# A change to a kernel

A Trainium2 kernel in Tile for eight cores. Each change is traced through the code before it is run; then its result is given, and at the end why.

## The inputs

From the reference program:

~~~python
D_MODEL = 1024
BATCH = 1
SEQ = 512
DEPTH = 1
HEAD_DIM = 64
MIX_WIDTH = D_MODEL
N_GROUPS = 4
GROUP_WIDTH = MIX_WIDTH // N_GROUPS
HEADS_PER_GROUP = GROUP_WIDTH // HEAD_DIM
FOX_HEADS = HEADS_PER_GROUP
MOBA_HEADS = HEADS_PER_GROUP
SB_HEADS = HEADS_PER_GROUP
SWA_HEADS = HEADS_PER_GROUP
SWA_KV_HEADS = SWA_HEADS // 2
SWA_KV_WIDTH = SWA_KV_HEADS * HEAD_DIM
QUERY_BLOCK = 128
MOBA_BLOCK = 256
MOBA_TOPK = 3
MOBA_QUERY_CHUNK = 32
SWA_WINDOW = 128
NUM_BUCKETS = 32
REL_MAX_DISTANCE = 1024
RMS_EPS = 1e-6
FORGET_BIAS_INIT = 2.0
NEG_INF = -1e30
ATTN_SCALE = HEAD_DIM ** -0.5
SPLIT_SIZES = (
    GROUP_WIDTH, GROUP_WIDTH, GROUP_WIDTH, FOX_HEADS, GROUP_WIDTH,
    GROUP_WIDTH, GROUP_WIDTH, GROUP_WIDTH, GROUP_WIDTH,
    GROUP_WIDTH, GROUP_WIDTH, GROUP_WIDTH, GROUP_WIDTH,
    GROUP_WIDTH, SWA_KV_WIDTH, SWA_KV_WIDTH, GROUP_WIDTH,
)
IN_WIDTH = sum(SPLIT_SIZES)
kernel_name = 'hybrid_fox_moba_stickbreak_swa_block'
_drawn_inputs = setup_float32
def setup_float32(seed: int = 0) -> dict:
    key = jax.random.key(0)
    ks = jax.random.split(key, 10)
    x = jax.random.normal(ks[0], (BATCH, SEQ, D_MODEL), jnp.float32)
    norm_gain = 1.0 + 0.02 * jax.random.normal(ks[1], (DEPTH, D_MODEL), jnp.float32)
    w_in = jax.random.normal(ks[2], (DEPTH, D_MODEL, IN_WIDTH), jnp.float32) * D_MODEL ** -0.5
    b_forget = FORGET_BIAS_INIT + 0.1 * jax.random.normal(ks[3], (DEPTH, FOX_HEADS), jnp.float32)
    fox_qk_gain = 1.0 + 0.02 * jax.random.normal(ks[4], (DEPTH, 2, HEAD_DIM), jnp.float32)
    moba_qk_gain = 1.0 + 0.02 * jax.random.normal(ks[5], (DEPTH, 2, HEAD_DIM), jnp.float32)
    swa_qk_gain = 1.0 + 0.02 * jax.random.normal(ks[6], (DEPTH, 2, HEAD_DIM), jnp.float32)
    sinks = 0.5 * jax.random.normal(ks[7], (DEPTH, SWA_HEADS), jnp.float32)
    w_out = jax.random.normal(ks[8], (DEPTH, MIX_WIDTH, D_MODEL), jnp.float32) * MIX_WIDTH ** -0.5
    rel_bias = 0.1 * jax.random.normal(ks[9], (NUM_BUCKETS, MOBA_HEADS + SWA_HEADS), jnp.float32)
    return {'x': x, 'norm_gain': norm_gain, 'w_in': w_in, 'b_forget': b_forget,
            'fox_qk_gain': fox_qk_gain, 'moba_qk_gain': moba_qk_gain, 'swa_qk_gain': swa_qk_gain,
            'sinks': sinks, 'w_out': w_out, 'rel_bias': rel_bias}
def setup_float32(seed=0):
    import zlib
    import numpy as np
    out = dict(_drawn_inputs(seed))
    spreads = {}
    factors = {'norm_gain': 6.858,
     'b_forget': 6.71,
     'fox_qk_gain': 8.0,
     'moba_qk_gain': 8.0,
     'swa_qk_gain': 8.0,
     'sinks': 8.0,
     'rel_bias': 8.0}
    for name, (base, spread) in spreads.items():
        noise = np.random.default_rng([zlib.crc32(name.encode()), seed]).standard_normal(out[name].shape)
        drawn = base * np.exp(spread * noise) if base else spread * noise
        out[name] = __import__('jax').numpy.asarray(drawn.astype(out[name].dtype))
    for name, factor in factors.items():
        out[name] = (out[name] * factor).astype(out[name].dtype)
    return out
def setup_inputs():
    return {k: jnp.asarray(v).astype(jnp.bfloat16) for k, v in setup_float32(0).items()}
~~~

## The kernel

This version passes the check below.

~~~python
import math
import numpy as np
import ml_dtypes
from concourse import mybir, bass
from concourse.libnrt import PhysicalAddress, get_dma_mask_from_physical, logical_to_physical_core_id
from concourse.kernels.custom_comms.operand import DstId, remote_transfer
BF = mybir.dt.bfloat16
F16 = mybir.dt.float16
F32 = mybir.dt.float32
AF = mybir.ActivationFunctionType
OP = mybir.AluOpType
AX = mybir.AxisListType
NEG = -1e30
EPS = 1e-6
def input_shard_spec():
    return {}
def rel_bucket(dist):
    d = np.maximum(dist, 0)
    ratio = np.log(np.maximum(d, 1).astype(np.float32) / np.float32(16)) / np.float32(math.log(64.0))
    large = np.minimum(16 + (ratio * np.float32(16)).astype(np.int32), 31)
    return np.where(d < 16, d, large)
def masks(me, dests, per):
    taken, out = 0, {}
    for pd in sorted(dests, key=lambda d: bin(get_dma_mask_from_physical(me, d)).count("1")):
        free = get_dma_mask_from_physical(me, pd) & ~taken
        mine = [e for e in range(16) if free >> e & 1][:per]
        assert len(mine) == per
        out[pd] = sum(1 << e for e in mine)
        taken |= out[pd]
    return out
def consts():
    p = np.arange(128)[:, None]
    f = np.arange(128)[None, :]
    ident = (p == f).astype(np.float32)
    anti = (p + f == 127).astype(np.float32)
    causal = np.where(f > p, NEG, 0.0)
    strict = np.where(f >= p, NEG, 0.0)
    upper = (p <= f).astype(np.float32)
    cb = np.concatenate([ident, anti, causal, strict, upper], 1).astype(ml_dtypes.bfloat16)
    oh = np.zeros((64, 2, 640), np.float32)
    for w in range(640):
        d = 511 - w
        oh[rel_bucket(np.array(d)) if d >= 0 else 32, 0, w] = 1.0 if d >= 0 else NEG
        ok = 0 <= d < 128
        oh[rel_bucket(np.array(d)) if ok else 32, 1, w] = 1.0 if ok else NEG
    return cb, oh.astype(ml_dtypes.bfloat16)
def kernel(tc, ins, outs):
    nc = tc.nc
    PE, ACT, DVE, POOL, SP = nc.tensor, nc.scalar, nc.vector, nc.gpsimd, nc.sync
    x, W, wout, out = ins["x"], ins["w_in"], ins["w_out"], outs[0]
    GROUPS = [list(range(8))]
    cb_np, oh_np = consts()
    cb_d = nc.inline_tensor(cb_np, name="cb_const")
    oh_d = nc.inline_tensor(oh_np, name="oh_const")
    nc_all = [mybir.EngineType.PE, mybir.EngineType.Activation, mybir.EngineType.DVE, mybir.EngineType.Pool, mybir.EngineType.SP]
    with tc.sbuf_pool(name="sb", bufs=1) as sb, tc.psum_pool(name="ps", bufs=1) as pp:
        def T(shape, dt, name):
            return sb.tile(shape, dt, name=name)
        banks = [pp.tile([128, 512], F32, name=f"bank{i}") for i in range(8)]
        rot = {"list": [3, 4, 5, 6], "n": 0}
        def PS(name, dt=F32, bank=None):
            if bank is None:
                bank = rot["list"][rot["n"] % len(rot["list"])]
                rot["n"] += 1
            ap = banks[bank][:]
            return ap if dt == F32 else ap.bitcast(dt)
        def rotate(*order):
            rot["list"], rot["n"] = list(order), 0
        yw = [T([128, 256], BF, f"y{w}") for w in range(2)]
        ya = [T([128, 8, 32], BF, f"ya{w}") for w in range(2)]
        oa = [T([128, 8, 256], BF, f"oa{w}") for w in range(2)]
        ow = [T([128, 256], BF, f"o{w}") for w in range(2)]
        def arms():
            for arm in tc.SwitchCoreId([mybir.EngineType.Pool], n=128):
                rank = arm.logical % 8
                ph = [logical_to_physical_core_id(arm.logical - rank + r, arm.node_id_4, trn_type="TRN2") for r in range(8)]
                yield arm.pa.phys, rank, ph
        def send(pd, m, sem, src, dst):
            pa = PhysicalAddress.from_phys(pd)
            return remote_transfer(dst_ids=[DstId(rid=pa.rid, pnc=pa.pnc)], dma_engine_mask=m, remote_sem=sem, src=src, dst=dst)
        with tc.manual_schedule(), tc.collective(replica_groups=GROUPS, shared_outs=[t[:] for t in ya + oa], sems=4) as cc:
            cb = T([128, 5, 128], BF, "cb")
            cbv = cb_d[:, :].rearrange("p (a b) -> p a b", a=5)
            xt = T([128, 4, 1024], BF, "xt")
            for t in range(4):
                (SP if t % 2 == 0 else ACT).dma_start(out=xt[:, t, :], in_=x[0, 128 * t:128 * t + 128, :])
                if t == 0:
                    ACT.dma_start(out=cb[:, 0, :], in_=cbv[:, 0, :])
            gn = T([128, 8], BF, "gn")
            oh = T([64, 640], BF, "oh")
            relx = T([64, 128], BF, "relx")
            gt = T([128, 128], BF, "gt")
            warm = T([128, 512], BF, "warm")
            DVE.memset(warm[:], 0.0)
            wp = PS("wp")
            for _ in range(6):
                PE.matmul(wp[:], lhsT=warm[:, 0:128], rhs=warm[:], start=True, stop=True)
            POOL.dma_start(out=gn[:], in_=ins["norm_gain"][0].rearrange("(p k) -> p k", p=128))
            DVE.memset(relx[:], 0.0)
            DVE.memset(relx[32:64, :], 1.0)
            DVE.memset(gt[:], 1.0)
            ACT.preload_act_table_set("natural_log_exp_and_others")
            pall = nc.partition_id()
            ty = pall >> 2
            h = pall & 3
            ty1 = nc.s_assert_within(ty, 0, 1, skip_runtime_bounds_check_because="core index is below 8")
            meanm = T([128, 128], BF, "meanm")
            meanq = T([128, 128], BF, "meanq")
            meank = T([128, 128], BF, "meank")
            onesb = T([128, 128], BF, "onesb")
            for z in (meanm, meanq, meank):
                DVE.memset(z[:], 0.0)
            DVE.memset(meanm[0:64, 0:64], 1.0 / 64)
            DVE.memset(meanm[64:128, 64:128], 1.0 / 64)
            DVE.memset(meanq[64:128, 0:64], 1.0 / 64)
            DVE.memset(meank[64:128, 64:128], 1.0 / 64)
            DVE.memset(onesb[:], 1.0)
            ones16 = T([128, 128], F16, "ones16")
            DVE.memset(ones16[:], 1.0)
            ones32 = T([128, 128], F32, "ones32")
            DVE.memset(ones32[:], 1.0)
            epsc = T([128, 1], F32, "epsc")
            DVE.memset(epsc[:], EPS)
            POOL.dma_start(out=relx[0:32, 0:1], in_=ins["rel_bias"][:, bass.ds(pall, 1)])
            POOL.dma_start(out=oh[:], in_=oh_d[:, :, :].rearrange("k a b -> k (a b)")[:, bass.ds(ty1 * 640, 640)])
            POOL.dma_start(out=gt[0:2, 0:64], in_=ins["fox_qk_gain"][0])
            POOL.dma_start(out=gt[0:2, 64:128], in_=ins["moba_qk_gain"][0])
            POOL.dma_start(out=gt[2:4, 64:128], in_=ins["swa_qk_gain"][0])
            kz = [T([128, 512], F16, f"kz{j}") for j in range(2)]
            cpad = T([128, 4, 128], BF, "cpad")
            qs = T([128, 512], F16, "qs")
            qw = T([128, 512], F16, "qw")
            gb = T([128, 8, 64], BF, "gb")
            POOL.tensor_copy(gb[:], gn[:].unsqueeze(2).to_broadcast([128, 8, 64]))
            for z in (*kz, cpad):
                POOL.memset(z[:], 0.0)
            POOL.memset(qs[64:128, :], 0.0)
            POOL.memset(qw[0:64, :], 0.0)
            Wv = W[0].rearrange("(p k) e -> p k e", p=128)
            wr = {n: T([128, 8, 129 if n == "v" else 128], BF, "wr" + n) for n in "qkvg"}
            o1 = h * 64
            kvfix = ty * (h - (h >> 1)) * 64
            seg = {
                ("q", 0): o1 + ty * 2052, ("q", 1): o1 + ty * (3076 - 1028) + 1028,
                ("k", 0): o1 + ty * 2052 + 256, ("k", 1): o1 + ty * (3332 - 1284) + 1284 - kvfix,
                ("v", 0): o1 + ty * 2052 + 512, ("v", 1): o1 + ty * (3460 - 1540) + 1540 - kvfix,
                ("g", 0): o1 + ty * (2820 - 772) + 772, ("g", 1): o1 + ty * (3588 - 1796) + 1796,
            }
            bf_ = T([128, 1], BF, "bfcol")
            sk_ = T([128, 1], BF, "skcol")
            for n in "qkvg":
                for j in range(2):
                    off = nc.s_assert_within(seg[(n, j)], 0, 3844 - 64, skip_runtime_bounds_check_because="column offset of a head")
                    SP.dma_start(out=wr[n][:, :, 64 * j:64 * j + 64], in_=Wv[:, :, bass.ds(off, 64)])
                if n == "v":
                    SP.dma_start(out=wr["v"][:, :, 128:129], in_=Wv[:, :, bass.ds(h + 768, 1)])
                    SP.dma_start(out=bf_[:], in_=ins["b_forget"][0:1, bass.ds(h, 1)].to_broadcast([128, 1]))
                    SP.dma_start(out=sk_[:], in_=ins["sinks"][0:1, bass.ds(h, 1)].to_broadcast([128, 1]))
            SP.dma_start(out=cb[:, 1:5, :], in_=cbv[:, 1:5, :])
            ext = T([1, 640], BF, "ext")
            BT = T([128, 512], BF, "BT")
            wo = T([128, 8, 1024], BF, "wo")
            xr = [T([128, 256], BF, f"xr{w}") for w in range(2)]
            ident, anti, causal, strict, upper = (cb[:, a, :] for a in range(5))
            xT = T([128, 8, 512], BF, "xT")
            ss = T([128, 4], F32, "ss")
            junk = T([128, 1024], BF, "junk")
            id16 = T([128, 128], F16, "id16")
            DVE.tensor_copy(id16[:], ident)
            for t in range(4):
                tp = PS(f"tp{t}", BF)
                xv = xt[:, t, :].rearrange("p (d k) -> p k d", k=8)
                for k in range(8):
                    PE.transpose(tp[:, 128 * k:128 * k + 128], xv[:, k, :], ident)
                tv, sl = tp[:].rearrange("p (k t) -> p k t", k=8), slice(128 * t, 128 * t + 128)
                DVE.tensor_copy(xT[:, 0:5, sl], tv[:, 0:5, :])
                if t == 0:
                    ACT.activation(junk[:], xt[:, t, :], AF.Square, accum_out=ss[:, t:t + 1])
                ACT.copy(xT[:, 5:8, sl], tv[:, 5:8, :])
            for t in range(1, 3):
                ACT.activation(junk[:], xt[:, t, :], AF.Square, accum_out=ss[:, t:t + 1])
            junk2 = T([128, 1024], BF, "junk2")
            bt0, bt1 = PS("bt0"), PS("bt1")
            PE.matmul(bt0[:], lhsT=relx[:], rhs=oh[:, 0:512], start=True, stop=True)
            PE.matmul(bt1[:, 0:128], lhsT=relx[:], rhs=oh[:, 512:640], start=True, stop=True)
            w16 = {}
            def wfold(n):
                cols = 129 if n == "v" else 128
                w16[n] = T([128, 8, cols], F16, "w16" + n)
                for j in range(2):
                    sl = slice(64 * j, 64 * j + 64)
                    DVE.tensor_tensor(w16[n][:, :, sl], wr[n][:, :, sl], gb[:], op=OP.mult)
                if n == "v":
                    DVE.tensor_tensor(w16[n][:, :, 128:129], wr[n][:, :, 128:129], gn[:].unsqueeze(2), op=OP.mult)
            def projT(n, ks=range(8)):
                for k in ks:
                    PE.matmul(pj[n][:], lhsT=w16[n][:, k, :], rhs=xT[:, k, :], start=k == 0, stop=k == 7)
            pj = {"q": PS("pjq", bank=0)}
            qp = pj["q"]
            wfold("q")
            DVE.scalar_tensor_tensor(junk2[:], xt[:, 3, :], 1.0, xt[:, 3, :], op0=OP.mult, op1=OP.mult, accum_out=ss[:, 3:4])
            lns = T([128, 4], F32, "lns")
            rr = T([128, 4], F32, "rr")
            ACT.activation(lns[:], ss[:], AF.Ln, scale=1.0 / 1024, bias=epsc[:])
            ACT.activation(rr[:], lns[:], AF.Exp, scale=-0.5)
            projT("q")
            gc = T([128, 4], F32, "gc")
            DVE.tensor_copy(ext[:, 0:512], bt0[0:1, :])
            DVE.tensor_copy(ext[:, 512:640], bt1[0:1, 0:128])
            src = ext[0:1, 0:512]
            src = bass.AP(tensor=src.tensor, offset=src.offset, ap=[list(src.ap[0]), [1, 128], [1, 512]])
            SP.dma_start(out=BT[:], in_=src)
            for a in range(4):
                SP.dma_start(out=wo[64 * (a % 2):64 * (a % 2) + 64, 4 * (a // 2):4 * (a // 2) + 4, :],
                             in_=wout[0, 256 * a:256 * a + 256, :].rearrange("(c p) e -> p c e", p=64))
            for w in range(2):
                for q in range(4):
                    SP.dma_start(out=xr[w][32 * q:32 * q + 32, :], in_=x[0, bass.ds(pall * 32 + 256 * w, 32), 256 * q:256 * q + 256])
            sq = T([128, 512], BF, "sqq")
            ACT.activation(sq[:], qp[:], AF.Square)
            wfold("k")
            sk2 = T([128, 512], BF, "sqk")
            ep = T([128, 4], F32, "ep")
            DVE.tensor_scalar(ep[:], ss[:], EPS / 1024, EPS * EPS, op0=OP.mult, op1=OP.add)
            de = T([128, 4, 128], BF, "de")
            dh = T([128, 4, 128], F16, "dh")
            for t in range(4):
                DVE.tensor_scalar(de[:, t, :], ident, ep[:, t:t + 1], None, op0=OP.mult)
            rT = T([128, 512], F32, "rT")
            def gains():
                gtp = PS("gtp", BF, bank=6)
                PE.transpose(gtp[:, 0:128], gt[:], ident)
                DVE.tensor_copy(gc[:], gtp[:, 0:4])
                DVE.tensor_scalar(gc[:, 1:2], gc[:, 1:2], 0.125, None, op0=OP.mult)
                DVE.tensor_scalar(gc[:, 3:4], gc[:, 3:4], 0.125, None, op0=OP.mult)
            bf32 = T([128, 1], F32, "bf32")
            POOL.tensor_copy(bf32[:], bf_[:])
            up32 = T([128, 128], F32, "up32")
            POOL.tensor_copy(up32[:], upper)
            uf = T([128, 4], F32, "uf")
            gate = T([128, 512], F32, "gate")
            gg = T([128, 512], F32, "gg")
            qf = T([128, 512], F16, "qf")
            cl = T([128, 512], F32, "cl")
            def2 = de[:].rearrange("p a b -> p (a b)")
            vn = T([128, 4, 128], F16, "vn")
            ynat = T([128, 4, 128], BF, "ynat")
            def proj_g(t, gp):
                for k in range(8):
                    PE.matmul(gp[:, 128 * t:128 * t + 128], lhsT=xT[:, k, 128 * t:128 * t + 128], rhs=w16["g"][:, k, :],
                              start=k == 0, stop=k == 7)
            def gate_arg(gp):
                DVE.tensor_tensor(gg[:].rearrange("p (a b) -> p a b", a=4), gp[:, :].rearrange("p (a b) -> p a b", a=4),
                                  rr[:].unsqueeze(2).to_broadcast([128, 4, 128]), op=OP.mult)
            def proj_v(t, vp):
                o = vp[:, 256 * (t % 2):256 * (t % 2) + 129]
                for k in range(8):
                    PE.matmul(o, lhsT=xT[:, k, 128 * t:128 * t + 128], rhs=w16["v"][:, k, :], start=k == 0, stop=k == 7)
            def evac_v(t, vp, act=False):
                src = vp[:, 256 * (t % 2):256 * (t % 2) + 128]
                if act:
                    ACT.activation(vn[:, t, :], src, AF.Copy, scale=rr[:, t:t + 1])
                else:
                    DVE.tensor_scalar(vn[:, t, :], src, rr[:, t:t + 1], None, op0=OP.mult)
            class Soft:
                def __init__(self, tag, i, lo, hi, n, score, head):
                    self.tag, self.i, self.lo, self.hi, self.n, self.score, self.head = tag, i, lo, hi, n, score, head
                def s0(self):
                    self.sc = PS("sc" + self.tag)
                    self.score(self.sc, self.i)
                def s1(self):
                    self.nm = T([128, 1], F32, "nm" + self.tag)
                    DVE.tensor_reduce(self.nm[:], self.sc[:, self.lo:self.hi], axis=AX.X, op=OP.max, negate=True)
                def s2(self):
                    t = self.tag
                    self.P = T([128, self.hi - self.lo], F16, "P" + t)
                    self.rs = T([128, 1], F32, "rs" + t)
                    ACT.activation(self.P[:], self.sc[:, self.lo:self.hi], AF.Exp, bias=self.nm[:], accum_out=self.rs[:])
                def s3(self):
                    self.pt = PS("pt" + self.tag, F16)
                    for j in range(self.n // 128):
                        sl = slice(128 * j, 128 * j + 128)
                        PE.transpose(self.pt[:, sl], self.P[:, sl], id16[:])
                def s4(self):
                    self.T = T([128, self.n], F16, "ptT" + self.tag)
                    evac(self.pt, self.T, self.n)
                    DVE.reciprocal(self.rs[:], self.rs[:])
            def evac(pt, ptT, n):
                m = {512: 320, 384: 256, 256: 128, 128: 128}[n]
                DVE.tensor_copy(ptT[:, 0:m], pt[:, 0:m])
                if m < n:
                    ACT.copy(ptT[:, m:n], pt[:, m:n])
            def pv(i, head, T_, blocks):
                o = po[:, 128 * i + 64 * head:128 * i + 64 * head + 64]
                for n, b in enumerate(blocks):
                    PE.matmul(o, lhsT=T_[:, 128 * n:128 * n + 128], rhs=vn[:, b, 64 * head:64 * head + 64],
                              start=n == 0, stop=n == len(blocks) - 1)
            def yhalf(i, head, rinv=None):
                sl = slice(128 * i + 64 * head, 128 * i + 64 * head + 64)
                out_ = ynat[:, i, 64 * head:64 * head + 64]
                if rinv is None:
                    DVE.tensor_tensor(out_, po[:, sl], gate[:, sl], op=OP.mult)
                else:
                    DVE.scalar_tensor_tensor(out_, po[:, sl], rinv, gate[:, sl], op0=OP.mult, op1=OP.mult)
            def yflip(i):
                yt = po[:, 128 * i:128 * i + 64].bitcast(BF)
                PE.transpose(yt, ynat[:, i, :], ident)
                DVE.tensor_copy(yw[i // 2][:, 128 * (i % 2):128 * (i % 2) + 128], yt)
            def exchange(w):
                for me, rank, ph in arms():
                    mk_ = masks(me, ph, 2)
                    cc.remote_dma_fused([send(pd, mk_[pd], cc.sems[w].sem, yw[w][:, 32 * r:32 * r + 32], ya[w][:, rank, :])
                                         for r, pd in enumerate(ph)])
            class Pipe:
                def __init__(self, units, mults, ends, hooks={}):
                    self.u, self.mults, self.ends, self.hooks = units, mults, ends, hooks
                def step(self, n):
                    u, N = self.u, len(self.u)
                    if n < N:
                        u[n].s3()
                    if 1 <= n <= N:
                        self.mults(u[n - 1])
                    if n + 3 < N:
                        u[n + 3].s0()
                    if n + 2 < N:
                        u[n + 2].s1()
                    if n + 1 < N:
                        u[n + 1].s2()
                    if n < N:
                        u[n].s4()
                    if n in self.hooks:
                        self.hooks[n]()
                    if 1 <= n <= N:
                        self.ends(u[n - 1])
            st_a, st_b = {}, {}
            rsq = T([128, 512], F32, "rsq")
            rsk = T([128, 512], F32, "rsk")
            po = PS("po", bank=7)
            with tc.If(pall < 4) as cmp:
                rotate(3, 4, 5, 6, 7, 3, 4, 5, 6, 0, 1, 5, 3, 2, 4, 0, 6, 5, 1, 2, 0, 5)
                mq, mk = PS("mq"), PS("mk")
                vp0, vp1 = PS("vp0"), PS("vp1")
                cp = PS("cp")
                pj["k"] = kp = PS("pjk", bank=1)
                gp = PS("pjg", bank=2)
                projT("k", range(5))
                PE.matmul(mq[:], lhsT=onesb[:], rhs=def2, start=True, stop=False)
                PE.matmul(mq[:], lhsT=meanm[:], rhs=sq[:], start=False, stop=True)
                projT("k", range(5, 8))
                gains()
                ACT.activation(rsq[:], mq[:], AF.Ln)
                ACT.activation(rsq[:], rsq[:], AF.Exp, scale=-0.5)
                ACT.activation(sk2[:], kp[:], AF.Square)
                PE.matmul(mk[:], lhsT=onesb[:], rhs=def2, start=True, stop=False)
                wfold("v")
                proj_v(0, vp0)
                PE.matmul(mk[:], lhsT=meanm[:], rhs=sk2[:], start=False, stop=True)
                ACT.activation(rsk[:], mk[:], AF.Ln)
                ACT.activation(rsk[:], rsk[:], AF.Exp, scale=-0.5)
                for t in range(1, 4):
                    proj_v(t, (vp0, vp1)[t // 2])
                au = T([128, 4], F32, "au")
                lf = T([128, 4], F32, "lf")
                pre = T([128, 5], F32, "pre")
                DVE.memset(pre[:], 0.0)
                DVE.scalar_tensor_tensor(qf[:], qp[:], gc[:, 0:1], rsq[:], op0=OP.mult, op1=OP.mult)
                wfold("g")
                DVE.scalar_tensor_tensor(kz[1][64:128, :], kp[64:128, :], gc[64:128, 1:2], rsk[64:128, :], op0=OP.mult, op1=OP.mult)
                for u in range(2):
                    ff = (vp0, vp1)[u][:, :].rearrange("p (a b) -> p a b", a=2)[:, :, 128:129]
                    DVE.tensor_tensor(uf[:, 2 * u:2 * u + 2].unsqueeze(2), ff, rr[:, 2 * u:2 * u + 2].unsqueeze(2), op=OP.mult)
                DVE.tensor_scalar(uf[:], uf[:], bf32[:], None, op0=OP.add)
                ACT.activation(au[:], uf[:], AF.Abs)
                ACT.activation(au[:], au[:], AF.Exp, scale=-1.0)
                ACT.activation(au[:], au[:], AF.Ln, bias=1.0)
                for t in range(4):
                    evac_v(t, (vp0, vp1)[t // 2], True)
                proj_g(0, gp)
                def moba(sc, i):
                    S = 128 * i + 128
                    PE.matmul(sc[:, 0:S], lhsT=anti, rhs=BT[:, 384 - 128 * i:512], start=True, stop=False)
                    PE.matmul(sc[:, 0:S], lhsT=qf[:, S - 128:S], rhs=kz[1][:, 0:S], start=False, stop=True)
                crow = T([128, 512], BF, "crow")
                res = T([128, 4], F32, "res")
                def pieces():
                    neg = cp[:, 0:4].unsqueeze(2)
                    r3 = res[:].unsqueeze(2)
                    DVE.tensor_scalar(cpad[:, :, 0:1], neg, -1.0, None, op0=OP.mult)
                    DVE.scalar_tensor_tensor(r3, neg, -1.0, cpad[:, :, 0:1], op0=OP.mult, op1=OP.subtract)
                    DVE.tensor_copy(cpad[:, :, 1:2], r3)
                    DVE.tensor_tensor(cpad[:, :, 2:3], r3, cpad[:, :, 1:2], op=OP.subtract)
                def crows():
                    cr = PS("cr", BF)
                    for t in range(4):
                        PE.transpose(cr[:, 128 * t:128 * t + 128], cpad[:, t, :], ident)
                    DVE.tensor_copy(crow[:], cr[:, 0:512])
                def fox(sc, i):
                    S = 128 * i + 128
                    PE.matmul(sc[:, 0:S], lhsT=onesb[:], rhs=crow[:, 0:S], start=True, stop=False)
                    PE.matmul(sc[:, S - 128:S], lhsT=ident, rhs=causal, start=False, stop=False)
                    PE.matmul(sc[:, 0:S], lhsT=qf[:, S - 128:S], rhs=kz[0][:, 0:S], start=False, stop=True)
                def mk_unit(j, i):
                    S = 128 * i + 128
                    return Soft(f"{'fm'[j]}{i}", i, 0, S, S, moba if j else fox, j)
                units = [mk_unit(j, i) for j, i in ((1, 3), (1, 2), (0, 3), (0, 2), (1, 1), (1, 0), (0, 1), (0, 0))]
                mobas = {x.i: x for x in units if x.head}
                def mults_b(u):
                    pv(u.i, u.head, u.T, range(u.i + 1))
                def ends_b(u):
                    if u.head == 0:
                        yhalf(u.i, 1, mobas[u.i].rs[:])
                        yhalf(u.i, 0, u.rs[:])
                        yflip(u.i)
                def gate1():
                    ACT.activation(cl[:], cl[:], AF.Exp, scale=-1.0)
                    ACT.activation(cl[:], cl[:], AF.Ln, bias=1.0)
                def gate2():
                    ACT.activation(cl[:], cl[:], AF.Exp, scale=-1.0)
                    POOL.tensor_tensor(gate[:], gg[:], cl[:], op=OP.mult)
                pb = Pipe(units, mults_b, ends_b, {0: gate1, 1: gate2})
                u = units
                u[0].s0()
                DVE.scalar_tensor_tensor(lf[:], uf[:], 0.0, au[:], op0=OP.min, op1=OP.subtract)
                DVE.tensor_tensor_scan(pre[:, 1:5], lf[:], lf[:], 0.0, op0=OP.add, op1=OP.bypass)
                PE.matmul(cp[:, 0:4], lhsT=up32[:], rhs=lf[:], start=True, stop=False)
                PE.matmul(cp[:, 0:4], lhsT=ones32[:], rhs=pre[:, 0:4], start=False, stop=True)
                u[1].s0()
                u[0].s1()
                u[0].s2()
                pieces()
                DVE.scalar_tensor_tensor(kz[0][0:64, :], kp[0:64, :], gc[0:64, 1:2], rsk[0:64, :], op0=OP.mult, op1=OP.mult)
                proj_g(1, gp)
                crows()
                u[1].s1()
                proj_g(2, gp)
                proj_g(3, gp)
                u[2].s0()
                gate_arg(gp)
                DVE.tensor_scalar(cl[:], gg[:], -80.0, None, op0=OP.max)
                for n in range(5):
                    pb.step(n)
            with cmp.Else():
                rotate_b = dict(rot)
                rotate(3, 4, 5, 6, 5, 3, 7, 0, 1, 6, 5, 3, 2, 4, 0, 1, 6, 3, 5)
                vp0, vp1 = PS("vp0"), PS("vp1")
                pj["k"] = kp = PS("pjk", bank=1)
                gp = PS("pjg", bank=2)
                r64 = T([128, 4], F32, "r64")
                DVE.tensor_scalar(r64[:], rr[:], 64.0, None, op0=OP.mult)
                for t in range(4):
                    DVE.tensor_scalar(dh[:, t, :], ident, r64[:, t:t + 1], None, op0=OP.mult)
                projT("k", range(4))
                rp = PS("rp", bank=6)
                PE.matmul(rp[:], lhsT=ones16[:], rhs=dh[:].rearrange("p a b -> p (a b)"), start=True, stop=True)
                projT("k", range(4, 8))
                ACT.activation(rT[:], rp[:], AF.Copy, scale=1.0 / 64)
                DVE.scalar_tensor_tensor(qs[0:64, :], qp[0:64, :], 0.125, rT[0:64, :], op0=OP.mult, op1=OP.mult)
                wfold("v")
                ma = PS("ma")
                PE.matmul(ma[:], lhsT=onesb[:], rhs=def2, start=True, stop=False)
                PE.matmul(ma[:], lhsT=meanq[:], rhs=sq[:], start=False, stop=False)
                ACT.activation(sk2[:], kp[:], AF.Square)
                gains()
                proj_v(0, vp0)
                PE.matmul(ma[:], lhsT=meank[:], rhs=sk2[:], start=False, stop=True)
                ACT.activation(rsq[:], ma[:], AF.Ln)
                ACT.activation(rsq[:], rsq[:], AF.Exp, scale=-0.5)
                ACT.preload_act_table_set("sigmoid_and_others")
                DVE.tensor_tensor(kz[0][0:64, :], kp[0:64, :], rT[0:64, :], op=OP.mult)
                bsw = T([128, 257], BF, "bsw")
                POOL.tensor_copy(bsw[:, 0:256], BT[:, 256:512])
                POOL.tensor_copy(bsw[:, 256:257], sk_[:])
                sg = T([128, 512], F32, "sg")
                def rev(t, n):
                    a = t[:, 0:n]
                    ap = [list(q) for q in a.ap]
                    return bass.AP(tensor=a.tensor, offset=a.offset + n - 1, ap=[ap[0], [-1, n]])
                class Stick:
                    def __init__(self, i):
                        self.i, self.S = i, 128 * i + 128
                    def score(self):
                        i, S = self.i, self.S
                        self.sc = PS(f"zc{i}")
                        PE.matmul(self.sc[:, 0:S], lhsT=qs[:, S - 128:S], rhs=kz[0][:, 0:S], start=True, stop=False)
                        PE.matmul(self.sc[:, S - 128:S], lhsT=ident, rhs=strict, start=False, stop=True)
                    def sig(self):
                        self.keep = T([128, self.S], F32, f"keep{self.i}")
                        ACT.activation(self.keep[:], self.sc[:, 0:self.S], AF.Sigmoid, scale=-1.0)
                        self.C = T([128, self.S + 1], F32, f"C{self.i}")
                        POOL.memset(self.C[:, self.S:self.S + 1], 1.0)
                    def scan(self):
                        S, C = self.S, self.C
                        DVE.tensor_tensor_scan(rev(C, S), rev(self.keep, S), rev(self.keep, S), 1.0, op0=OP.mult, op1=OP.bypass)
                        self.aa = T([128, S], F16, f"aa{self.i}")
                        (POOL if self.i >= 2 else DVE).tensor_tensor(self.aa[:], C[:, 1:S + 1], C[:, 0:S], op=OP.subtract)
                    def flip(self):
                        self.pt = PS(f"apt{self.i}", F16)
                        for b in range(self.i + 1):
                            PE.transpose(self.pt[:, 128 * b:128 * b + 128], self.aa[:, 128 * b:128 * b + 128], id16[:])
                    def out(self):
                        self.T = T([128, self.S], F16, f"aptT{self.i}")
                        DVE.tensor_copy(self.T[:], self.pt[:, 0:self.S])
                def swa(sc, i):
                    lo = 128 if i == 0 else 0
                    k0 = 128 * (i - 1) + lo
                    PE.matmul(sc[:, lo:257], lhsT=anti, rhs=bsw[:, lo:257], start=True, stop=False)
                    PE.matmul(sc[:, lo:256], lhsT=qw[:, 128 * i:128 * i + 128], rhs=kz[1][:, k0:128 * i + 128], start=False, stop=True)
                s3_, s2_, s1_, s0_ = sticks = [Stick(i) for i in (3, 2, 1, 0)]
                swas = [Soft(f"w{i}", i, 128 if i == 0 else 0, 257, 128 if i == 0 else 256, swa, 1) for i in (3, 2, 1, 0)]
                def mults_a(u):
                    i, nb = u.i, u.n // 128
                    pv(i, 0, sticks[3 - i].T, range(i + 1))
                    pv(i, 1, u.T, range(i - nb + 1, i + 1))
                def ends_a(u):
                    yhalf(u.i, 0)
                    yhalf(u.i, 1, u.rs[:])
                    yflip(u.i)
                proj_v(1, vp0)
                s3_.score()
                wfold("g")
                DVE.scalar_tensor_tensor(qw[64:128, :], qp[64:128, :], gc[64:128, 2:3], rsq[0:64, :], op0=OP.mult, op1=OP.mult)
                DVE.scalar_tensor_tensor(kz[1][64:128, :], kp[64:128, :], gc[64:128, 3:4], rsq[64:128, :], op0=OP.mult, op1=OP.mult)
                s3_.sig()
                proj_v(2, vp1)
                s2_.score()
                s2_.sig()
                proj_v(3, vp1)
                evac_v(0, vp0)
                evac_v(1, vp0)
                s1_.score()
                s0_.score()
                s1_.sig()
                s0_.sig()
                s3_.scan()
                for t in range(4):
                    proj_g(t, gp)
                s2_.scan()
                w3, w2, w1, w0 = swas
                w3.s0()
                w2.s0()
                s3_.flip()
                gate_arg(gp)
                ACT.activation(sg[:], gg[:], AF.Sigmoid)
                ACT.preload_act_table_set("natural_log_exp_and_others")
                POOL.tensor_tensor(gate[:], gg[:], sg[:], op=OP.mult)
                w3.s1()
                w3.s2()
                w2.s1()
                w2.s2()
                s2_.flip()
                s1_.scan()
                s3_.out()
                evac_v(2, vp1)
                evac_v(3, vp1)
                w1.s0()
                w3.s3()
                s2_.out()
                w3.s4()
                w0.s0()
                w1.s1()
                w1.s2()
                w2.s3()
                s0_.scan()
                mults_a(w3)
                w2.s4()
                s1_.flip()
                s0_.flip()
                w0.s1()
                w0.s2()
                ends_a(w3)
                mults_a(w2)
                w1.s3()
                ends_a(w2)
            exchange(1)
            with tc.If(pall < 4) as cmp:
                rotate_a = dict(rot)
                rot.update(rotate_b)
                for n in range(5, 9):
                    pb.step(n)
            with cmp.Else():
                rot.update(rotate_a)
                s1_.out()
                w1.s4()
                w0.s3()
                s0_.out()
                w0.s4()
                mults_a(w1)
                mults_a(w0)
                ends_a(w1)
                ends_a(w0)
            exchange(0)
            for w in (1, 0):
                cc.wait_inc(cc.sems[w], 16, acquire=[ya[w][:]])
                op_ = PS(f"op{w}", bank=3 if w else 4)
                for c in range(8):
                    for q in range(4):
                        PE.matmul(op_[32 * q:32 * q + 32, 0:256], lhsT=ya[w][:, c, :], rhs=wo[:, c, 256 * q:256 * q + 256],
                                  start=c == 0, stop=c == 7)
                DVE.tensor_tensor(ow[w][:], op_[:, 0:256], xr[w][:], op=OP.add)
                for me, rank, ph in arms():
                    m = get_dma_mask_from_physical(me, ph[0])
                    m = sum(1 << e for e in [e for e in range(16) if m >> e & 1][:8])
                    cc.remote_dma_fused([send(ph[0], m, cc.sems[2 + w].sem, ow[w][:], oa[w][:, rank, :])])
                    if rank == 0:
                        cc.wait_inc(cc.sems[2 + w], 64, acquire=[oa[w][:]])
        with tc.If(pall == 0):
            for w in (1, 0):
                ov = out[0, 256 * w:256 * w + 256, :].rearrange("(r t) (q j) -> q t r j", r=8, q=4)
                for q in range(4):
                    (SP if q % 2 else ACT).dma_start(out=ov[q], in_=oa[w][32 * q:32 * q + 32])
~~~

## The check

Each version is built for the chip and then run in the instruction-level simulator with its race detector on. The run must end, and the outputs must be finite and agree with the reference within bounds. A version can fail by a data race, a semaphore race, a deadlock, NaN or inf, wrong values, a read of memory that it has not written, or a refusal by the build. The simulator fills memory that was never written with NaN and refuses most reads of bytes that still belong to an earlier tile. Tile gives a tile its slot at its first write; tiles of one tag take their slots in the order in which the code first writes them, while other ready work may be reordered; a deadlock over slots is found when the kernel is built.

## Change 1, to the kernel above

~~~diff
--- before.py
+++ after.py
@@ -173,13 +173,13 @@
                 for k in range(8):
                     PE.transpose(tp[:, 128 * k:128 * k + 128], xv[:, k, :], ident)
                 tv, sl = tp[:].rearrange("p (k t) -> p k t", k=8), slice(128 * t, 128 * t + 128)
-                DVE.tensor_copy(xT[:, 0:5, sl], tv[:, 0:5, :])
-                if t == 0:
+                if t < 3:
+                    DVE.tensor_copy(xT[:, :, sl], tv)
                     ACT.activation(junk[:], xt[:, t, :], AF.Square, accum_out=ss[:, t:t + 1])
-                ACT.copy(xT[:, 5:8, sl], tv[:, 5:8, :])
-            for t in range(1, 3):
-                ACT.activation(junk[:], xt[:, t, :], AF.Square, accum_out=ss[:, t:t + 1])
-            junk2 = T([128, 1024], BF, "junk2")
+                else:
+                    DVE.tensor_copy(xT[:, 0:5, sl], tv[:, 0:5, :])
+                    ACT.copy(xT[:, 5:8, sl], tv[:, 5:8, :])
+            ACT.activation(junk[:], xt[:, 3, :], AF.Square, accum_out=ss[:, 3:4])
             bt0, bt1 = PS("bt0"), PS("bt1")
             PE.matmul(bt0[:], lhsT=relx[:], rhs=oh[:, 0:512], start=True, stop=True)
             PE.matmul(bt1[:, 0:128], lhsT=relx[:], rhs=oh[:, 512:640], start=True, stop=True)
@@ -198,7 +198,6 @@
             pj = {"q": PS("pjq", bank=0)}
             qp = pj["q"]
             wfold("q")
-            DVE.scalar_tensor_tensor(junk2[:], xt[:, 3, :], 1.0, xt[:, 3, :], op0=OP.mult, op1=OP.mult, accum_out=ss[:, 3:4])
             lns = T([128, 4], F32, "lns")
             rr = T([128, 4], F32, "rr")
             ACT.activation(lns[:], ss[:], AF.Ln, scale=1.0 / 1024, bias=epsc[:])
@@ -224,8 +223,9 @@
             DVE.tensor_scalar(ep[:], ss[:], EPS / 1024, EPS * EPS, op0=OP.mult, op1=OP.add)
             de = T([128, 4, 128], BF, "de")
             dh = T([128, 4, 128], F16, "dh")
-            for t in range(4):
-                DVE.tensor_scalar(de[:, t, :], ident, ep[:, t:t + 1], None, op0=OP.mult)
+            def eps_diag():
+                for t in range(4):
+                    DVE.tensor_scalar(de[:, t, :], ident, ep[:, t:t + 1], None, op0=OP.mult)
             rT = T([128, 512], F32, "rT")
             def gains():
                 gtp = PS("gtp", BF, bank=6)
@@ -284,7 +284,11 @@
                 def s4(self):
                     self.T = T([128, self.n], F16, "ptT" + self.tag)
                     evac(self.pt, self.T, self.n)
+                    self.scale_gate()
+                def scale_gate(self):
+                    sl = slice(128 * self.i + 64 * self.head, 128 * self.i + 64 * self.head + 64)
                     DVE.reciprocal(self.rs[:], self.rs[:])
+                    POOL.tensor_scalar(gate[:, sl], gate[:, sl], self.rs[:], None, op0=OP.mult)
             def evac(pt, ptT, n):
                 m = {512: 320, 384: 256, 256: 128, 128: 128}[n]
                 DVE.tensor_copy(ptT[:, 0:m], pt[:, 0:m])
@@ -295,43 +299,43 @@
                 for n, b in enumerate(blocks):
                     PE.matmul(o, lhsT=T_[:, 128 * n:128 * n + 128], rhs=vn[:, b, 64 * head:64 * head + 64],
                               start=n == 0, stop=n == len(blocks) - 1)
-            def yhalf(i, head, rinv=None):
-                sl = slice(128 * i + 64 * head, 128 * i + 64 * head + 64)
-                out_ = ynat[:, i, 64 * head:64 * head + 64]
-                if rinv is None:
-                    DVE.tensor_tensor(out_, po[:, sl], gate[:, sl], op=OP.mult)
-                else:
-                    DVE.scalar_tensor_tensor(out_, po[:, sl], rinv, gate[:, sl], op0=OP.mult, op1=OP.mult)
-            def yflip(i):
-                yt = po[:, 128 * i:128 * i + 64].bitcast(BF)
-                PE.transpose(yt, ynat[:, i, :], ident)
-                DVE.tensor_copy(yw[i // 2][:, 128 * (i % 2):128 * (i % 2) + 128], yt)
+            def ytile(i):
+                DVE.tensor_tensor(ynat[:, i, :], po[:, 128 * i:128 * i + 128], gate[:, 128 * i:128 * i + 128], op=OP.mult)
+            def yflip_pe(i):
+                PE.transpose(po[:, 128 * i:128 * i + 64].bitcast(BF), ynat[:, i, :], ident)
+            def yflip_out(i):
+                DVE.tensor_copy(yw[i // 2][:, 128 * (i % 2):128 * (i % 2) + 128], po[:, 128 * i:128 * i + 64].bitcast(BF))
+            def filler(n):
+                for _ in range(n):
+                    PE.matmul(banks[6][:], lhsT=warm[:, 0:128], rhs=warm[:], start=True, stop=True)
             def exchange(w):
                 for me, rank, ph in arms():
                     mk_ = masks(me, ph, 2)
                     cc.remote_dma_fused([send(pd, mk_[pd], cc.sems[w].sem, yw[w][:, 32 * r:32 * r + 32], ya[w][:, rank, :])
                                          for r, pd in enumerate(ph)])
             class Pipe:
-                def __init__(self, units, mults, ends, hooks={}):
-                    self.u, self.mults, self.ends, self.hooks = units, mults, ends, hooks
-                def step(self, n):
+                def __init__(self, units, hooks):
+                    self.u, self.hooks = units, hooks
+                def step(self, n, parts="abc"):
                     u, N = self.u, len(self.u)
-                    if n < N:
-                        u[n].s3()
-                    if 1 <= n <= N:
-                        self.mults(u[n - 1])
-                    if n + 3 < N:
-                        u[n + 3].s0()
-                    if n + 2 < N:
-                        u[n + 2].s1()
-                    if n + 1 < N:
-                        u[n + 1].s2()
-                    if n < N:
-                        u[n].s4()
-                    if n in self.hooks:
-                        self.hooks[n]()
-                    if 1 <= n <= N:
-                        self.ends(u[n - 1])
+                    if "a" in parts:
+                        self.hooks("pe", n)
+                        if n < N:
+                            u[n].s3()
+                        if 1 <= n <= N:
+                            pv(u[n - 1].i, u[n - 1].head, u[n - 1].T, range(u[n - 1].i + 1))
+                        if n + 3 < N:
+                            u[n + 3].s0()
+                        if n + 2 < N:
+                            u[n + 2].s1()
+                        if n + 1 < N:
+                            u[n + 1].s2()
+                    if "b" in parts:
+                        self.hooks("dve", n)
+                    if "c" in parts:
+                        if n < N:
+                            u[n].s4()
+                        self.hooks("end", n)
             st_a, st_b = {}, {}
             rsq = T([128, 512], F32, "rsq")
             rsk = T([128, 512], F32, "rsk")
@@ -343,16 +347,17 @@
                 cp = PS("cp")
                 pj["k"] = kp = PS("pjk", bank=1)
                 gp = PS("pjg", bank=2)
+                eps_diag()
+                wfold("v")
                 projT("k", range(5))
                 PE.matmul(mq[:], lhsT=onesb[:], rhs=def2, start=True, stop=False)
                 PE.matmul(mq[:], lhsT=meanm[:], rhs=sq[:], start=False, stop=True)
                 projT("k", range(5, 8))
+                ACT.activation(rsq[:], mq[:], AF.Ln)
+                ACT.activation(sk2[:], kp[:], AF.Square)
+                ACT.activation(rsq[:], rsq[:], AF.Exp, scale=-0.5)
                 gains()
-                ACT.activation(rsq[:], mq[:], AF.Ln)
-                ACT.activation(rsq[:], rsq[:], AF.Exp, scale=-0.5)
-                ACT.activation(sk2[:], kp[:], AF.Square)
                 PE.matmul(mk[:], lhsT=onesb[:], rhs=def2, start=True, stop=False)
-                wfold("v")
                 proj_v(0, vp0)
                 PE.matmul(mk[:], lhsT=meanm[:], rhs=sk2[:], start=False, stop=True)
                 ACT.activation(rsk[:], mk[:], AF.Ln)
@@ -362,10 +367,13 @@
                 au = T([128, 4], F32, "au")
                 lf = T([128, 4], F32, "lf")
                 pre = T([128, 5], F32, "pre")
+                kg = T([128, 512], F32, "kg")
                 DVE.memset(pre[:], 0.0)
+                wfold("g")
                 DVE.scalar_tensor_tensor(qf[:], qp[:], gc[:, 0:1], rsq[:], op0=OP.mult, op1=OP.mult)
-                wfold("g")
                 DVE.scalar_tensor_tensor(kz[1][64:128, :], kp[64:128, :], gc[64:128, 1:2], rsk[64:128, :], op0=OP.mult, op1=OP.mult)
+                ACT.activation(kg[0:64, :], kp[0:64, :], AF.Copy, scale=gc[0:64, 1:2])
+                POOL.tensor_tensor(kz[0][0:64, :], kg[0:64, :], rsk[0:64, :], op=OP.mult)
                 for u in range(2):
                     ff = (vp0, vp1)[u][:, :].rearrange("p (a b) -> p a b", a=2)[:, :, 128:129]
                     DVE.tensor_tensor(uf[:, 2 * u:2 * u + 2].unsqueeze(2), ff, rr[:, 2 * u:2 * u + 2].unsqueeze(2), op=OP.mult)
@@ -376,6 +384,7 @@
                 for t in range(4):
                     evac_v(t, (vp0, vp1)[t // 2], True)
                 proj_g(0, gp)
+                proj_g(1, gp)
                 def moba(sc, i):
                     S = 128 * i + 128
                     PE.matmul(sc[:, 0:S], lhsT=anti, rhs=BT[:, 384 - 128 * i:512], start=True, stop=False)
@@ -403,42 +412,54 @@
                     S = 128 * i + 128
                     return Soft(f"{'fm'[j]}{i}", i, 0, S, S, moba if j else fox, j)
                 units = [mk_unit(j, i) for j, i in ((1, 3), (1, 2), (0, 3), (0, 2), (1, 1), (1, 0), (0, 1), (0, 0))]
-                mobas = {x.i: x for x in units if x.head}
-                def mults_b(u):
-                    pv(u.i, u.head, u.T, range(u.i + 1))
-                def ends_b(u):
-                    if u.head == 0:
-                        yhalf(u.i, 1, mobas[u.i].rs[:])
-                        yhalf(u.i, 0, u.rs[:])
-                        yflip(u.i)
-                def gate1():
-                    ACT.activation(cl[:], cl[:], AF.Exp, scale=-1.0)
-                    ACT.activation(cl[:], cl[:], AF.Ln, bias=1.0)
-                def gate2():
-                    ACT.activation(cl[:], cl[:], AF.Exp, scale=-1.0)
-                    POOL.tensor_tensor(gate[:], gg[:], cl[:], op=OP.mult)
-                pb = Pipe(units, mults_b, ends_b, {0: gate1, 1: gate2})
+                def hooks(where, n):
+                    if where == "end":
+                        if n == 3:
+                            ytile(3)
+                        if n == 4:
+                            ytile(2)
+                        if n == 7:
+                            ytile(1)
+                        if n == 8:
+                            ytile(0)
+                    if where == "pe":
+                        if n == 4:
+                            yflip_pe(3)
+                        if n == 5:
+                            yflip_pe(2)
+                        if n in (6, 7, 8):
+                            filler(1)
+                    if where == "dve":
+                        if n == 0:
+                            ACT.activation(cl[:], cl[:], AF.Ln, bias=1.0)
+                            ACT.activation(cl[:], cl[:], AF.Exp, scale=-1.0)
+                            POOL.tensor_tensor(gate[:], gg[:], cl[:], op=OP.mult)
+                        if n == 4:
+                            yflip_out(3)
+                        if n == 5:
+                            yflip_out(2)
+                pb = Pipe(units, hooks)
                 u = units
                 u[0].s0()
+                proj_g(2, gp)
+                u[0].s1()
+                u[0].s2()
                 DVE.scalar_tensor_tensor(lf[:], uf[:], 0.0, au[:], op0=OP.min, op1=OP.subtract)
                 DVE.tensor_tensor_scan(pre[:, 1:5], lf[:], lf[:], 0.0, op0=OP.add, op1=OP.bypass)
+                u[1].s0()
                 PE.matmul(cp[:, 0:4], lhsT=up32[:], rhs=lf[:], start=True, stop=False)
                 PE.matmul(cp[:, 0:4], lhsT=ones32[:], rhs=pre[:, 0:4], start=False, stop=True)
-                u[1].s0()
-                u[0].s1()
-                u[0].s2()
+                proj_g(3, gp)
+                u[1].s1()
                 pieces()
-                DVE.scalar_tensor_tensor(kz[0][0:64, :], kp[0:64, :], gc[0:64, 1:2], rsk[0:64, :], op0=OP.mult, op1=OP.mult)
-                proj_g(1, gp)
                 crows()
-                u[1].s1()
-                proj_g(2, gp)
-                proj_g(3, gp)
-                u[2].s0()
                 gate_arg(gp)
                 DVE.tensor_scalar(cl[:], gg[:], -80.0, None, op0=OP.max)
+                ACT.activation(cl[:], cl[:], AF.Exp, scale=-1.0)
+                u[2].s0()
                 for n in range(5):
                     pb.step(n)
+                pb.step(5, "ab")
             with cmp.Else():
                 rotate_b = dict(rot)
                 rotate(3, 4, 5, 6, 5, 3, 7, 0, 1, 6, 5, 3, 2, 4, 0, 1, 6, 3, 5)
@@ -449,17 +470,18 @@
                 DVE.tensor_scalar(r64[:], rr[:], 64.0, None, op0=OP.mult)
                 for t in range(4):
                     DVE.tensor_scalar(dh[:, t, :], ident, r64[:, t:t + 1], None, op0=OP.mult)
+                eps_diag()
+                wfold("v")
                 projT("k", range(4))
                 rp = PS("rp", bank=6)
                 PE.matmul(rp[:], lhsT=ones16[:], rhs=dh[:].rearrange("p a b -> p (a b)"), start=True, stop=True)
                 projT("k", range(4, 8))
                 ACT.activation(rT[:], rp[:], AF.Copy, scale=1.0 / 64)
-                DVE.scalar_tensor_tensor(qs[0:64, :], qp[0:64, :], 0.125, rT[0:64, :], op0=OP.mult, op1=OP.mult)
-                wfold("v")
                 ma = PS("ma")
                 PE.matmul(ma[:], lhsT=onesb[:], rhs=def2, start=True, stop=False)
                 PE.matmul(ma[:], lhsT=meanq[:], rhs=sq[:], start=False, stop=False)
                 ACT.activation(sk2[:], kp[:], AF.Square)
+                DVE.scalar_tensor_tensor(qs[0:64, :], qp[0:64, :], 0.125, rT[0:64, :], op0=OP.mult, op1=OP.mult)
                 gains()
                 proj_v(0, vp0)
                 PE.matmul(ma[:], lhsT=meank[:], rhs=sk2[:], start=False, stop=True)
@@ -511,10 +533,6 @@
                     i, nb = u.i, u.n // 128
                     pv(i, 0, sticks[3 - i].T, range(i + 1))
                     pv(i, 1, u.T, range(i - nb + 1, i + 1))
-                def ends_a(u):
-                    yhalf(u.i, 0)
-                    yhalf(u.i, 1, u.rs[:])
-                    yflip(u.i)
                 proj_v(1, vp0)
                 s3_.score()
                 wfold("g")
@@ -567,27 +585,41 @@
                 s0_.flip()
                 w0.s1()
                 w0.s2()
-                ends_a(w3)
+                ytile(3)
                 mults_a(w2)
                 w1.s3()
-                ends_a(w2)
+                yflip_pe(3)
+                s1_.out()
+                yflip_out(3)
+                ytile(2)
+                yflip_pe(2)
+                yflip_out(2)
             exchange(1)
             with tc.If(pall < 4) as cmp:
                 rotate_a = dict(rot)
                 rot.update(rotate_b)
-                for n in range(5, 9):
+                pb.step(5, "c")
+                for n in range(6, 9):
                     pb.step(n)
+                for i in (1, 0):
+                    yflip_pe(i)
+                for i in (1, 0):
+                    yflip_out(i)
             with cmp.Else():
                 rot.update(rotate_a)
-                s1_.out()
                 w1.s4()
                 w0.s3()
                 s0_.out()
                 w0.s4()
                 mults_a(w1)
                 mults_a(w0)
-                ends_a(w1)
-                ends_a(w0)
+                filler(2)
+                ytile(1)
+                ytile(0)
+                for i in (1, 0):
+                    yflip_pe(i)
+                for i in (1, 0):
+                    yflip_out(i)
             exchange(0)
             for w in (1, 0):
                 cc.wait_inc(cc.sems[w], 16, acquire=[ya[w][:]])
~~~

### Trace

1. Hunks in order:
   - Prologue: for t = 0..2 one DVE copy fills `xT[:, :, sl]`. `ss[:, 3:4]` now comes from ACT and `junk2` goes.
   - The `de` writes become `eps_diag()`.
   - `s4` gains `scale_gate`, a POOL multiply in place on `gate`.
   - `yhalf`/`yflip` become `ytile`, `yflip_pe` and `yflip_out` on `po` (bank 7). `filler` writes bank 6.
   - `Pipe.step` has parts a, b, c and string hooks.
   - Fox/MoBA branch: `eps_diag`, `wfold` and `proj_g` move, `kz[0]` goes through a new `kg`, the gate chain is split, and step 5 "ab" runs before `exchange(1)`.
   - Else branch: `eps_diag`, `wfold("v")`, `qs` and `s1_.out()` move, and the ends are replaced.

2. Prologue. `tv` is [128, 8, 128] bf16 over one 2 KiB bank, and `xT[:, :, sl]` has the same shape. For t = 3 the two copies cover k 0:5 and 5:8. `ss` columns 0..2 are written inside the loop and column 3 just after it, all before `ACT.activation(lns[:], ss[:], ...)`. `junk2` has no remaining reader. All four columns are filled.

3. Is `de` written before it is read? `def2` is a view of `de`. In the first branch `eps_diag()` precedes the `mq` matmul. In Else it precedes the `ma` matmul. `ep` is computed before the If. Each core takes one branch, so each has its own write.

4. Space. `junk2` was 1024 x 2 = 2048 bytes per partition and `kg` is 512 x 4 = 2048 bytes. The total is level.

5. `kg`. ACT reads `kp[0:64]` from bank 1 with scale `gc[0:64, 1:2]`. `gains()` wrote `gc` earlier, including the 0.125. POOL then multiplies two SBUF operands, `kg` and `rsk`, both on partitions 0:64, so POOL touches no PSUM. `rsk` is complete after its Exp, which is issued earlier. `kz[0][64:128]` keeps the POOL memset zeros. The product is the former kp·gain·rsk. The first reader is `fox` in `u[2].s0()`, later.

6. Rotation in the first branch. The list begins mq 3, mk 4, vp0 5, vp1 6, cp 7. Calls in the new order:
   - u0.s0 3, u1.s0 4, `cr` 5, u2.s0 6.
   - Step 0: pt 0, u3 1. Step 1: pt 5, u4 3. Step 2: pt 2, u5 4.
   - Step 3: pt 0, u6 6. Step 4: pt 5, u7 1. Step 5: pt 2. Step 6: 0. Step 7: 5.
   
   That is 22 entries used of 22. Step 5 "a" takes bank 2 before `rotate_b` is saved, and `rot.update(rotate_b)` resumes at bank 0 for step 6. The count holds.

7. Does `filler` overwrite something live in bank 6? In the first branch, bank 6 holds the scores of u6 from step 3. `s1` of u6 is in step 4 and `s2` in step 5 "a". Fillers begin at step 6. u7's scores sit in bank 1. The matmul uses the tracked tile `banks[6]`, so it waits for ACT's read. Nothing reads bank 6 afterwards, because `op_` uses banks 3 and 4.

8. The same question in Else. Sequence: vp0 3, vp1 4, ma 5, s3 6, s2 5, s1 3, s0 7, w3 0, w2 1, s3.flip 6, s2.flip 5, w1 3, w3.s3 2, w0 4, w2.s3 0, s1.flip 1, s0.flip 6, w1.s3 3, w0.s3 5. The last occupant of bank 6 is `s0_.flip()`, and `s0_.out()` copies it out before `filler(2)`. `warm` was memset in the prologue and is never rewritten. Moving `s1_.out()` forward changes no bank: it reads bank 1 after `s1_.flip()`.

9. `scale_gate` against the gate's creation. In the first branch `gate = gg * cl` is issued in hook "dve" 0 and `u[0].s4()` follows in part "c" of step 0. In Else the POOL product comes before `w3.s4()`. Each unit scales one slice once: i = 3, head 1 is columns 448:512, and i = 0, head 0 is 0:64. The stick heads have no `s4`, so their columns stay unscaled, as `yhalf(i, 0)` left them.
   - Both writers are POOL and act on the same partitions, so each Q7 core meets only its own rows. The Trainium skill's GPSIMD page names the hazard only for partitions that another core wrote.
   - `self.rs` crosses from DVE to POOL through a tracked tile.

10. The gate chain. `cl = max(gg, -80)`, Exp(-cl) before the loop, then Ln(1 + cl) and Exp(-cl) in hook 0. That gives 1/(1 + e^-g). The maximum, e^80 ≈ 5.5e34, is finite in fp32, and `cl` is not touched between.

11. Does `ytile` see finished products? The unit order is (1,3), (1,2), (0,3), (0,2), (1,1), (1,0), (0,1), (0,0).
   - i = 3: pv of u0 in step 1 and u2 in step 3, with `s4` by step 2. `ytile(3)` is at the end of step 3.
   - i = 2: pv of u1 in step 2 and u3 in step 4. `ytile(2)` is at the end of step 4.
   - i = 1: u4 in step 5, u6 in step 7, then `ytile(1)`.
   - i = 0: u5 in step 6, u7 in step 8, then `ytile(0)`.
   
   In Else, `w3.s4` and `mults_a(w3)` precede `ytile(3)`, `mults_a(w2)` and `w2.s4` precede `ytile(2)`, and both w1 and w0 are complete before the last two. `ytile` has one PSUM tensor input, which is legal on DVE.

12. Transposes into bank 7. `yflip_pe(3)` writes fp32 columns 384:448 at step 4, after `ytile(3)` read them. The PSUM page of the Trainium skill says that a 2-byte transpose clears the bank's written bits, so an open group would lose its sum. Each `pv` group runs from start to stop without interruption, and no transpose lies inside one. `yflip_pe(2)` at step 5 precedes pv(u4). In the second block both flips follow `ytile(0)`. Finished data survives, since only bits are cleared.
   - `cp` in bank 7 has its two matmuls adjacent on that bank (`proj_g(3)` comes later, in bank 2). `pieces()` reads it before any `pv`.

13. Exchange contents. `yw[1]` needs i = 3 and 2: `yflip_out(3)` in step 4 "b" and `yflip_out(2)` in step 5 "b", both before `exchange(1)`. Else writes both too. `yw[0]` receives i = 1 and 0 before `exchange(0)`. Semaphore counts and destinations are unchanged.

14. Other accumulations. `gp` groups 0..3 each finish before the next in bank 2, and `gate_arg` follows `proj_g(3)`. `mk` stays open in bank 4 while `proj_v(0)` uses bank 5. In Else, `rp` in bank 6 is copied to `rT` before `gains()` reuses the bank, and `qs` reads `rT` afterwards. `ma` in bank 5 has no other writer while open.

15. Cycles. PE's `yflip_pe` waits for DVE's `ytile`, which waits for POOL's scaling, which waits for DVE's reciprocal in an earlier `s4`. Every wait points backwards in issue order. In step 5 "a", pv(u4) needs `u4.T` from step 4 "c", also earlier. No loop appears.

16. Leftover names. No call of `yhalf`, `yflip`, `ends_a`, `ends_b`, `gate1` or `gate2` remains, and the `Pipe(units, hooks)` arguments match its constructor.

17. Weighing. No fault is found. The riskiest new access is `filler` on bank 6 beside u6's scores. It is closed by `u[n + 1].s2()` at step 5, before the fillers at `n in (6, 7, 8)`, and in Else by `s0_.out()`. Next is POOL's `tensor_scalar` with a pointer scalar, whose operands are all fp32 in SBUF. The forecast is a pass.

Verdict before the run: it passes the check (chance of passing: 88 in 100).

### Result

The version passed the check.

## Why change 1 passed

A near version read memory that it had not written, or went out of bounds:

~~~text
concourse.bass_interp.WorkerFailure: Worker process crashed during simulation: 1 (exit code 1), 2 (exit code 1), 3 (exit code 1), 4 (exit code 1)
Worker 1 raised RuntimeError: Attempt to read data for sbuf tensor gate_305 (id: 63) accessed memory that's uninitialized
(The other workers' errors are in this exception's `raised`, and on stderr.)
~~~

From that version to this one:

~~~diff
--- before.py
+++ after.py
@@ -423,10 +423,4 @@
                         if n == 8:
                             ytile(0)
-                        if n == 0:
-                            ACT.activation(cl[:], cl[:], AF.Ln, bias=1.0)
-                            ACT.activation(cl[:], cl[:], AF.Exp, scale=-1.0)
-                            POOL.tensor_tensor(gate[:], gg[:], cl[:], op=OP.mult)
-                            for x in pend:
-                                x.scale_gate()
                     if where == "pe":
                         if n == 4:
@@ -437,9 +431,12 @@
                             filler(1)
                     if where == "dve":
+                        if n == 0:
+                            ACT.activation(cl[:], cl[:], AF.Ln, bias=1.0)
+                            ACT.activation(cl[:], cl[:], AF.Exp, scale=-1.0)
+                            POOL.tensor_tensor(gate[:], gg[:], cl[:], op=OP.mult)
                         if n == 4:
                             yflip_out(3)
                         if n == 5:
                             yflip_out(2)
-                pend = []
                 pb = Pipe(units, hooks)
                 u = units
~~~

The tight place is the new read of `gate` in `scale_gate`: `POOL.tensor_scalar(gate[:, sl], gate[:, sl], self.rs[:], ...)`. It runs inside `s4`, so the product that creates `gate` must come before the first `s4`. In the `pall < 4` branch, `Pipe.step` calls `self.hooks("dve", n)`, then `u[n].s4()`, then `self.hooks("end", n)`. This version creates `gate` under `where == "dve"` at `n == 0`, so `gate[:] = gg * cl` stands before `u[0].s4()` reads columns 448:512.

The near version had the same three lines under `where == "end"`. Unit 0 then scaled a `gate` that nothing had written, and the message says so: "sbuf tensor gate_305 ... accessed memory that's uninitialized". Its `for x in pend: x.scale_gate()` ran over an empty list and deferred nothing, because `s4` called `scale_gate` directly. The message names only the tensor, but `u[0].s4()` holds the only read of `gate` that the near version issues before the product.

The rule is the checker's, stated with the check: a version can fail by a read of memory that it has not written, and POOL's read of the never-written `gate` was refused. In the passing code before the change, `gate` was first read in `yhalf`, well after `gate2` at step 1, so a late creation did no harm. In Else, `POOL.tensor_tensor(gate[:], gg[:], sg[:], ...)` stands before `w3.s4()`.

On a chip. No chip run of this version is shown, and a pass in the simulator leaves that open.

The trace in hindsight. The forecast was right. Step 9 decided it: hook "dve" 0 creates `gate` and `u[0].s4()` follows in part "c", which is exactly the order that the near version broke. Step 17 ranked `filler` on bank 6 as the riskiest access and named POOL's `tensor_scalar`, the instruction that reads `gate`, only for its operands, not for its order after the first write, though step 9 had closed that. Recounted: 22 rotation entries for 22 calls, columns 448:512 for unit 0, and 2048 bytes each for `junk2` and `kg`. The pass settles, for the simulator, POOL's `tensor_scalar` with a pointer scalar and the fillers. No step rested on left-out lines.

To carry over. When a change moves a multiply on a shared buffer into an earlier pipeline stage, check, inside the step function, that the hook which first writes the buffer runs before the first unit's stage that now reads it.
